# A change to a kernel

A Trainium2 kernel in raw Bass. Each change is traced through the code before it is run; then its result is given, and at the end why.

## The inputs

From the reference program:

~~~python
D_MODEL = 1024
BATCH = 1
SEQ = 512
DEPTH = 1
CHUNK = 64
D_MIX = D_MODEL
LRU_WIDTH = D_MIX // 4
LRU_HEADS = 4
LRU_HEAD_DIM = LRU_WIDTH // LRU_HEADS
CONV_WIDTH = 4
LRU_C = 8.0
FOX_WIDTH = D_MIX // 2
FOX_HEAD_DIM = 64
FOX_HEADS = FOX_WIDTH // FOX_HEAD_DIM
Q_BLOCK = 128
RWKV_WIDTH = D_MIX - LRU_WIDTH - FOX_WIDTH
RWKV_HEAD_DIM = 64
RWKV_HEADS = RWKV_WIDTH // RWKV_HEAD_DIM
DECAY_RANK = 32
AAA_RANK = 32
GATE_RANK = 64
N_GROUPS = 4
EXPERTS_PER_GROUP = 4
N_EXPERTS = N_GROUPS * EXPERTS_PER_GROUP
TOP_K = 2
D_EXPERT = 256
NORM_EPS = 1e-6
GN_EPS = 64e-5
LRU_COLS = 2 * LRU_WIDTH
FOX_COLS = 3 * FOX_WIDTH + FOX_HEADS
RWKV_COLS = 3 * RWKV_WIDTH + DECAY_RANK + AAA_RANK + GATE_RANK
D_IN = LRU_COLS + FOX_COLS + RWKV_COLS
DEPTH_2 = 2
CHUNK_2 = 128
RET_HEADS = 4
RET_QK_DIM = 128
RET_V_DIM = 256
RET_QK_WIDTH = RET_HEADS * RET_QK_DIM
RET_V_WIDTH = RET_HEADS * RET_V_DIM
GMLP_GROUPS = 4
GMLP_WIDTH = D_MODEL
GMLP_GROUP_DIM = GMLP_WIDTH // GMLP_GROUPS
def setup_inputs(seed=0):
    out = dict(first_inputs(seed))
    for name, value in second_inputs(seed + 1).items():
        if name != "x":
            out[name + "_2"] = value
    return out
def setup_inputs(seed=0):
    import zlib
    import numpy as np
    out = dict(_drawn_inputs(seed))
    spreads = {}
    factors = {'lru_ba': 8.0,
     'lru_bx': 8.0,
     'lru_norm_g': 3.165,
     'fox_qnorm_g': 3.039,
     'fox_knorm_g': 4.147,
     'fox_norm_g': 3.015,
     'rwkv_w2': 8.0,
     'rwkv_a0': 3.407,
     'rwkv_kk': 4.609,
     'rwkv_ka': 3.477,
     'rwkv_ln_g': 5.893,
     'rwkv_ln_b': 8.0,
     'norm2_g': 3.059,
     'router_gb': 3.899,
     'router_eb': 5.293,
     'b_ada_2': 3.19,
     'norm1_2': 8.0,
     'norm2_2': 6.185,
     'bs_gmlp_2': 4.513,
     'vnorm_gmlp_2': 28.388,
     'b_pool_2': 51.645,
     'pool_scale_2': 3.768,
     'final_norm_2': 7.975}
    for name, (base, spread) in spreads.items():
        noise = np.random.default_rng([zlib.crc32(name.encode()), seed]).standard_normal(out[name].shape)
        drawn = base * np.exp(spread * noise) if base else spread * noise
        out[name] = __import__('jax').numpy.asarray(drawn.astype(out[name].dtype))
    for name, factor in factors.items():
        out[name] = (out[name] * factor).astype(out[name].dtype)
    return out
~~~

## The kernel

This version passes the check below. Parts that the changes do not touch are left out, as marked.

~~~python
from contextlib import ExitStack, contextmanager
import concourse.bass as bass
import numpy as np
from concourse import mybir
F32 = mybir.dt.float32
F32R = mybir.dt.float32r
I32 = mybir.dt.int32
ALU = mybir.AluOpType
ACT = mybir.ActivationFunctionType
AX = mybir.AxisListType
P = 128
TOK = 512
TB = TOK // P
D = 1024
KT = D // P
SLAB_COLS = 256
SLAB = KT * SLAB_COLS
EPS = 1e-6
GN_EPS = 64e-5
IN1_PAIRS, OUT1_PAIRS = 6, 2
GROUPS, PER_GROUP = 4, 4
STAIRS = TB + GROUPS - 1
EXPERT_STEPS = STAIRS * PER_GROUP
MOE_SLABS = 3 * EXPERT_STEPS
MOE_RAW, MOE_W = 6, 4
LAYERS_AT = IN1_PAIRS + OUT1_PAIRS
LAYERS = 2
L_Q, L_K, L_V, L_G = 0, 1, 2, 4
L_VS, L_BR0, L_U, L_P, L_BR1 = 6, 8, 12, 14, 16
L_POOL, L_BR2 = 20, 21
L_WOUT, L_FF = 25, 27
FF_GROUPS = 4
LAYER_PAIRS = L_FF + 4 * FF_GROUPS
PAIRS = LAYERS_AT + LAYERS * LAYER_PAIRS
ADA_COLS = 48
ADA_RING = 6
ADA_EARLY = 28
CH = 64
NCH = TOK // CH
HEADS = 4
LOG_DECAY = -float(np.exp(np.float32(-0.5)))
WIN = (2, 4, 8, 16)
TWO_PI = 2.0 * float(np.pi)
RET_SCALE = float(np.float32(P) ** np.float32(-0.5))
def _places(sizes):
    out, at = {}, 0
    for name, n in sizes:
        out[name] = slice(at, at + n)
        at += n
    return out, at
V1, V1_COLS = _places([
    ("norm1", 8), ("conv_w", 8), ("conv_b", 2), ("lru_ba", 2), ("lru_bx", 2), ("lru_lambda", 2),
    ("lru_norm", 2), ("fox_fb", 1), ("fox_qn", 1), ("fox_kn", 1), ("fox_norm", 4), ("mu", 7),
    ("w0", 2), ("a0", 2), ("kk", 2), ("ka", 2), ("rk", 2), ("ln_g", 2), ("ln_b", 2), ("norm2", 8),
    ("c", 8), ("inv_freq", 1), ("sign", 1), ("final", 8), ("router_b", 20), ("router_w", 160), ("decay_k", 4),
    ("inv_count", 64), ("ranks", 4), ("blk_end", 3), ("blk_no", 3), ("step", STAIRS), ("step4", STAIRS),
    ("step12", STAIRS), ("slot", TB)])
V2, V2_COLS = _places([("norm1", 8), ("norm2", 8), ("vnorm", 8), ("b_pool", 8), ("pool_scale", 8)])
C1, C1_COLS = _places([
    ("gram", 512), ("x0", 128), ("x0t", 128), ("levels", 640), ("causal", 128),
    ("lora", 256), ("lru_wa", 256), ("lru_wx", 256), ("halves", 32)])
INVERSE_LEVELS = 5
def gate_slab(x, part):
    return x * 3 - 1 + part if x else part
def down_slab(x):
    return 3 * x + 4 if x < EXPERT_STEPS - 1 else MOE_SLABS - 1
def slab_use(q):
    for x in range(EXPERT_STEPS):
        for part in range(2):
            if gate_slab(x, part) == q:
                return x, part
        if down_slab(x) == q:
            return x, 2
class Steps:
    def __init__(self, eng, done):
        self.eng, self.done, self.n, self.own = eng, done, 0, 0
    def again(self, eng):
        self.eng = eng
        return self
    def __call__(self, ins, sem=None, value=None):
        if sem is None:
            self.own += 1
            ins.then_inc(self.done, 1)
            self.eng.wait_ge(self.done, self.n + self.own)
        else:
            ins.then_inc(sem, 1)
            self.eng.wait_ge(sem, value)
    @contextmanager
    def loop(self, count, steps):
        base = self.n + self.own
        with self.eng.Fori(0, count) as i:
            self.n, self.own = base + i * steps, 0
            yield i
            assert self.own == steps, (self.own, steps)
        self.n, self.own = base + count * steps, 0
def build(nc, t):
    with ExitStack() as whole:
        def sb(name, shape, dt=F32, ctx=whole):
            return ctx.enter_context(nc.sbuf_tensor("sb_" + name, shape, dt))
        def over(name, base, skip, shape, dt=F32):
            return nc.alloc_sbuf_tensor_at("sb_" + name, shape, dt, offset=nc.lookup_mloc(base).addr + 4 * skip)
        def sem(name):
            return whole.enter_context(nc.semaphore(name))
        lead = sb("lead", [P, 224])
        xT = sb("xT", [P, KT, TOK])
        h_hi = sb("h_hi", [P, KT, TOK], F32R)
        h_lo = sb("h_lo", [P, KT, TOK], F32R)
        raw = [sb(f"raw{j}", [P, SLAB]) for j in range(2)]
        w_hi = [sb(f"w_hi{j}", [P, SLAB], F32R) for j in range(2)]
        w_lo = [sb(f"w_lo{j}", [P, SLAB], F32R) for j in range(2)]
        T = sb("T", [P, 4, TOK])
        ident = sb("ident", [P, P])
        ones = sb("ones", [P, P])
        vec = sb("vec", [P, 512])
        mod = vec[:, V1_COLS:V1_COLS + ADA_COLS]
        pd = [whole.enter_context(nc.psum_tensor(f"pd{i}", [P, TOK], F32)) for i in range(4)]
        px = [whole.enter_context(nc.psum_tensor(f"px{i}", [P, TOK], F32)) for i in range(4)]
        raw_loaded = [sem(f"raw_loaded{j}") for j in range(2)]
        w_hi_ready = [sem(f"w_hi_ready{j}") for j in range(2)]
        w_lo_ready = [sem(f"w_lo_ready{j}") for j in range(2)]
        slab_done = [sem(f"slab_done{j}") for j in range(2)]
        slab_out = [sem(f"slab_out{j}") for j in range(2)]
        steps = {}
        loops_begun = sem("loops_begun")
        scalar_steps, vector_steps = sem("scalar_steps"), sem("vector_steps")
        x_loaded = [sem(f"x_loaded{n}") for n in range(4)]
        vec_loaded, out_stored = sem("vec_loaded"), sem("out_stored")
        ada_loaded = [sem(f"ada_loaded{n}") for n in range(ADA_RING)]
        ada_used, c_row_loaded, c_row_ready = sem("ada_used"), sem("c_row_loaded"), sem("c_row_ready")
        c_row_silu = sem("c_row_silu")
        norm_sq, norm_sum, norm_root = sem("norm_sq"), sem("norm_sum"), sem("norm_root")
        norm_added = sem("norm_added")
        norm_val, norm_hi, h_ready = sem("norm_val"), sem("norm_hi"), sem("h_ready")
        y_val, y_hi_ready, y_ready = sem("y_val"), sem("y_hi_ready"), sem("y_ready")
        def v1(name, i=0, rows=slice(0, P)):
            return vec[rows, V1[name].start + i:V1[name].start + i + 1]
        def inner(eng, count):
            eng.sem_inc(loops_begun, 1)
            return eng.Fori(0, count)
        def split(act, m, j):
            act.wait_ge(raw_loaded[j], 16 * m + 16)
            if not isinstance(m, int) or m > 0:
                act.wait_ge(slab_done[j], m)
            act.copy(w_hi[j][:], raw[j][:]).then_inc(w_hi_ready[j], 1)
        def split_next(act, m, j):
            split(act, m + j, 1 - j)
        def remainder(pool, m, j):
            pool.wait_ge(w_hi_ready[j], m + 1)
            pool.tensor_tensor(w_lo[j][:], raw[j][:], w_hi[j][:].bitcast(F32),
                               ALU.subtract).then_inc(w_lo_ready[j], 1)
        def slab_starts(pe, m, j):
            pe.wait_ge(w_lo_ready[j], m + 1)
            if not isinstance(m, int) or m > 0:
                pe.wait_ge(slab_out[j], m)
        def slab_rows(pe, m, j, hi, lo, ready=None):
            slab_starts(pe, m, j)
            for k in range(KT):
                if ready is not None:
                    pe.wait_ge(ready[0], ready[1] + k + 1)
                slab_piece(pe, j, k, hi, lo)
        def slab_piece(pe, j, k, hi, lo):
            for f in range(2):
                cols = slice(k * SLAB_COLS + f * P, k * SLAB_COLS + f * P + P)
                out = pd[2 * j + f][:]
                pe.matmul(out, w_hi[j][:, cols], hi[:, k], start=(k == 0), stop=False)
                pe.matmul(out, w_hi[j][:, cols], lo[:, k], start=False, stop=False)
                last = pe.matmul(out, w_lo[j][:, cols], hi[:, k], start=False, stop=(k == KT - 1))
            if k == KT - 1:
                last.then_inc(slab_done[j], 1)
        def slab_tokens(pe, m, j, hi, lo):
            slab_starts(pe, m, j)
            for b in range(TB):
                out = pd[2 * j + b // 2][:, (b % 2) * SLAB_COLS:(b % 2 + 1) * SLAB_COLS]
                toks = slice(b * P, (b + 1) * P)
                for k in range(KT):
                    cols = slice(k * SLAB_COLS, (k + 1) * SLAB_COLS)
                    pe.matmul(out, hi[:, k, toks], w_hi[j][:, cols], start=(k == 0), stop=False)
                    pe.matmul(out, lo[:, k, toks], w_hi[j][:, cols], start=False, stop=False)
                    last = pe.matmul(out, hi[:, k, toks], w_lo[j][:, cols], start=False,
                                     stop=(k == KT - 1))
            last.then_inc(slab_done[j], 1)
        def norm_squares(act, sq, parts):
            for n in parts:
                act.activation(sq[:, 2 * n:2 * n + 2], xT[:, 2 * n:2 * n + 2], ACT.Square).then_inc(norm_sq, 1)
        def norm_scalar(act, u, sq, shift=None, first=0):
            norm_squares(act, sq, range(first, 4))
            act.wait_ge(norm_sum, u + 1)
            act.activation(T[:, 0], px[0][:], ACT.Sqrt, bias=EPS, scale=1.0 / D).then_inc(norm_root, 1)
            for k in range(KT):
                act.wait_ge(norm_val, 8 * u + k + 1)
                if shift is None:
                    ins = act.copy(h_hi[:, k], sq[:, k])
                else:
                    ins = act.activation(h_hi[:, k], sq[:, k], ACT.Identity, bias=shift(k))
                ins.then_inc(norm_hi, 1)
        def norm_tensor(pe, u, sq):
            for n in range(4):
                pe.wait_ge(norm_sq, 4 * u + n + 1)
                for k in range(2 * n, 2 * n + 2):
                    last = pe.matmul(px[0][:], ones[:], sq[:, k], start=(k == 0), stop=(k == KT - 1))
            last.then_inc(norm_sum, 1)
        def norm_tail(pe, u, sq, added):
            pe.wait_ge(norm_added, added)
            for k in (0, 1):
                pe.matmul(px[0][:], ones[:], sq[:, k], start=(k == 0), stop=False)
            pe.wait_ge(norm_sq, 4 * u + 4)
            for k in (6, 7):
                last = pe.matmul(px[0][:], ones[:], sq[:, k], start=False, stop=(k == 7))
            last.then_inc(norm_sum, 1)
        def norm_add(dve, u, sq, added):
            for n in (1, 2):
                dve.wait_ge(norm_sq, 4 * u + n + 1)
                dve.tensor_tensor(sq[:, 0:2], sq[:, 0:2], sq[:, 2 * n:2 * n + 2], ALU.add).then_inc(norm_added, 1)
                dve.wait_ge(norm_added, added - 2 + n)
        def slabs_to_x(pe, m, hi, lo, ready, u, sq, added):
            for n in range(4):
                slab_rows(pe, m + n // 2, n % 2, hi, lo, ready if n == 0 else None)
            norm_tail(pe, u, sq, added)
        def slabs_to_x_scalar(act, m, sq, more=True):
            for n in range(4):
                if more or n < 3:
                    split_next(act, m + n // 2, n % 2)
                if n:
                    act.wait_ge(slab_out[(n - 1) % 2], m + (n - 1) // 2 + 1)
                    norm_squares(act, sq, [n - 1])
            act.wait_ge(slab_out[1], m + 2)
        def norm_vector(dve, v, u, sq, gain, shift=None):
            dve.wait_ge(norm_root, u + 1)
            v(dve.reciprocal(T[:, 1], T[:, 0]))
            for step in range(KT + 1):
                if step < KT:
                    dve.scalar_tensor_tensor(sq[:, step], xT[:, step], gain(step), T[:, 1], ALU.mult,
                                             ALU.mult).then_inc(norm_val, 1)
                if step == 0:
                    continue
                k = step - 1
                dve.wait_ge(norm_hi, 8 * u + k + 1)
                if shift is None:
                    ins = dve.tensor_tensor(h_lo[:, k], sq[:, k], h_hi[:, k].bitcast(F32), ALU.subtract)
                else:
                    ins = dve.scalar_tensor_tensor(h_lo[:, k], sq[:, k], shift(k),
                                                   h_hi[:, k].bitcast(F32), ALU.add, ALU.subtract)
                ins.then_inc(h_ready, 1)
            dve.wait_ge(h_ready, 8 * u + 8)
        ada_early = [over(f"ada_early{n}", h_hi if n < 4 else h_lo, n % 4 * D, [P, D])[:] for n in range(ADA_RING)]
        c_row = T[:, 2:4].rearrange("p a n -> p (a n)")
        def ada_load(sp, n, tiles):
            if n >= ADA_RING:
                sp.wait_ge(ada_used, n - ADA_RING + 1)
            sp.dma_start(tiles[n % ADA_RING], t["ada"][n]).then_inc(ada_loaded[n % ADA_RING], 16)
        def ada_dot(dve, at, slot, rounds, tiles, row, into):
            dve.wait_ge(ada_loaded[slot], 16 * rounds + 16)
            dve.tensor_tensor_reduce(tiles[slot], tiles[slot], row, 1.0, 0.0, ALU.mult, ALU.add,
                                     into).then_inc(ada_used, 1)
        Y = sb("Y", [P, KT, TOK])
        stage = ExitStack()
        M = sb("M", [P, 36, TOK], ctx=stage)
        fl = sb("fl", [P, TOK], ctx=stage)
        c1 = sb("c1", [P, C1_COLS], ctx=stage)
        blk = sb("blk", [P, P], ctx=stage)
        small = sb("small", [P, 64], ctx=stage)
        A = M[:, 0:8]
        B_dec, B_a, kk = M[:, 8:10], M[:, 10:12], M[:, 12:14]
        cum = M[:, 14:16]
        G = M[:, 4:20]
        g_out, bonus = M[:, 20:22], M[:, 22:24]
        QR = M[:, 24:28].rearrange("p (a b) n -> p a b n", a=2)
        b_s, k_s = M[:, 28:30], M[:, 30:32]
        CT, YS = b_s, k_s
        v_tok = M[:, 32:34].rearrange("p a (b c) -> p (a b) c", b=2)
        k_tok = M[:, 34:36].rearrange("p a (b c) -> p (a b) c", b=2)
        b_tok = M[:, 2:4].rearrange("p a (b c) -> p (a b) c", b=2)
        OT = M[:, 28:30]
        X, XT = Y[:, 0:4], Y[:, 4:8]
        S_old, W_sb, U_sb, S_bd = T[:, 0, 0:256], T[:, 1, 0:256], T[:, 1, 256:512], T[:, 2, 0:256]
        d_end = small[:, 0:16].rearrange("p (a b) -> p a b", a=2)
        lru_x, lru_g = M[:, 0:2], M[:, 30:32]
        xc, lr, li, la, lb, lh = (M[:, n:n + 2] for n in (6, 8, 10, 12, 14, 16))
        q_raw, k_att = M[:, 24:28], M[:, 2:6]
        v_att = M[:, 32:36]
        o_att = M[:, 28:32]
        sq_att = Y[:, 2:6]
        qk_rstd = T[0:16, 3]
        spread = Y[0:16, 0:2].rearrange("p a n -> p (a n)")
        fl_a, fl_b = Y[0:8, 0], Y[0:8, 1]
        probs, probsT = M[:, 6:10], M[:, 10:14]
        def qz(h):
            return M[:, 18 + h] if h < 6 else M[:, h - 6]
        maskneg = c1[:, C1["causal"]]
        def cc(name):
            return c1[:, C1[name]]
        def item(h, b):
            return b * HEADS + h
        stage_sems = []
        def stage_sem(name):
            stage_sems.append(nc.alloc_semaphore(name=name))
            return stage_sems[-1]
        c_loaded = stage_sem("c_loaded")
        shifted, lora_in, lora_w, lora_a, lora_g = (stage_sem(n) for n in (
            "shifted", "lora_in", "lora_w", "lora_a", "lora_g"))
        dec_out, gate_a, gate_g = stage_sem("dec_out"), stage_sem("gate_a"), stage_sem("gate_g")
        kk_raw, kk_sq, kk_sum, kk_root = stage_sem("kk_raw"), stage_sem("kk_sq"), stage_sem("kk_sum"), stage_sem("kk_root")
        bonus_in, bonus_sum, cum_ready, prev_ready = (stage_sem(n) for n in (
            "bonus_in", "bonus_sum", "cum_ready", "prev_ready"))
        decays, scaled = stage_sem("decays"), stage_sem("scaled")
        tr_done, tr_out = stage_sem("tr_done"), stage_sem("tr_out")
        gram_done, gram_out, x0_out, x0_ready = (stage_sem(n) for n in (
            "gram_done", "gram_out", "x0_out", "x0_ready"))
        ct_ready, ct_x, ct_x_out, x_ct_x, x_next = (stage_sem(n) for n in (
            "ct_ready", "ct_x", "ct_x_out", "x_ct_x", "x_next"))
        seq_w, seq_w_out, seq_u, seq_u_out, seq_s, seq_s_out, seq_o, seq_o_out = (stage_sem(n) for n in (
            "seq_w", "seq_w_out", "seq_u", "seq_u_out", "seq_s", "seq_s_out", "seq_o", "seq_o_out"))
        ln_mean, ln_cen, ln_sq, ln_var, ln_root, y_rwkv = (stage_sem(n) for n in (
            "ln_mean", "ln_cen", "ln_sq", "ln_var", "ln_root", "y_rwkv"))
        lru_xc, lru_gates, lru_acts, lru_sqrt_in, lru_b, lru_val, lru_sq, lru_sum, lru_root, y_lru = (
            stage_sem(n) for n in ("lru_xc", "lru_gates", "lru_acts", "lru_sqrt_in", "lru_b", "lru_val",
                             "lru_sq", "lru_sum", "lru_root", "y_lru"))
        lru_gelu = stage_sem("lru_gelu")
        qk_inv, qk_spread = stage_sem("qk_inv"), stage_sem("qk_spread")
        qk_sq, qk_sum, qk_root, qk_ready, fl_soft, negc_ready = (stage_sem(n) for n in (
            "qk_sq", "qk_sum", "qk_root", "qk_ready", "fl_soft", "negc_ready"))
        sc_done, sc_max, sc_exp, sc_prob, sc_tr, sc_tr_out, sc_pv, pair_out = (stage_sem(n) for n in (
            "sc_done", "sc_max", "sc_exp", "sc_prob", "sc_tr", "sc_tr_out", "sc_pv", "pair_out"))
        fox_sq, fox_sum, fox_root, y_fox, fl_in = (stage_sem(n) for n in (
            "fox_sq", "fox_sum", "fox_root", "y_fox", "fl_in"))
        UNITS = [(h, qb) for h in range(8) for qb in range(TB)]
        mixers = ExitStack()
        block = mixers.enter_context(nc.Block())
        @block.sync
        def _(sp):
            for n in range(4):
                sp.dma_start(xT[:, 2 * n:2 * n + 2], t["x"][:, 2 * n:2 * n + 2]).then_inc(x_loaded[n], 16)
            sp.dma_start(ones[:], t["ones"]).then_inc(vec_loaded, 16)
            sp.dma_start(vec[:, 0:V1_COLS], t["vec1"]).then_inc(vec_loaded, 16)
            for j in range(2):
                sp.dma_start(raw[j][:], t["slabs"][j]).then_inc(raw_loaded[j], 16)
            sp.dma_start(c1[:], t["c1"]).then_inc(c_loaded, 16)
            sp.dma_start(blk[:], t["blk"]).then_inc(c_loaded, 16)
            sp.dma_start(ident[:], t["ident"]).then_inc(c_loaded, 16)
            with sp.Fori(1, IN1_PAIRS + 1) as m:
                for j in range(2):
                    sp.wait_ge(w_lo_ready[j], m)
                    sp.dma_start(raw[j][:], t["slabs"][bass.ds(2 * m + j, 1)]).then_inc(raw_loaded[j], 16)
            for j in range(2):
                sp.wait_ge(slab_done[j], IN1_PAIRS)
            for n in range(ADA_EARLY):
                ada_load(sp, n, ada_early)
        @block.gpsimd
        def _(pool):
            pool.memset(fl[:], 0.0).then_inc(fl_in, 1)
            with pool.Fori(0, IN1_PAIRS) as m:
                for j in range(2):
                    remainder(pool, m, j)
            remainder(pool, IN1_PAIRS, 0)
            pool.wait_ge(c_row_silu, 1)
            pool.wait_ge(y_lru, 2)
            pool.wait_ge(qk_ready, 8)
            pool.tensor_copy(c_row, c1[:, 0:D]).then_inc(c_row_ready, 1)
        @block.tensor
        def _(pe):
            pe.wait_ge(vec_loaded, 32)
            norm_tensor(pe, 0, M[:, 0:8])
            for m in range(2):
                for j in range(2):
                    slab_rows(pe, m, j, h_hi, h_lo, (h_ready, 0) if m + j == 0 else None)
            def pieces(m, j, first, count):
                if first == 0:
                    slab_starts(pe, m, j)
                for k in range(first, first + count):
                    slab_piece(pe, j, k, h_hi, h_lo)
            pieces(2, 0, 0, 4)
            pe.wait_ge(c_loaded, 48)
            pe.wait_ge(lora_in, 1)
            lora = cc("lora")
            for n, (rows, done) in enumerate(((slice(0, 32), lora_w), (slice(32, 64), lora_a))):
                for j in range(2):
                    last = pe.matmul(px[2 * n + j][:], lora[rows, j * P:(j + 1) * P], T[rows, 3],
                                     start=True, stop=True)
                last.then_inc(done, 1)
            pieces(2, 0, 4, 2)
            pe.wait_ge(dec_out, 2)
            for j in range(2):
                last = pe.matmul(px[j][:], lora[64:128, j * P:(j + 1) * P], T[64:128, 3],
                                 start=True, stop=True)
            last.then_inc(lora_g, 1)
            pieces(2, 0, 6, 2)
            pe.wait_ge(gate_a, 2)
            for j in range(2):
                pe.wait_ge(kk_sq, j + 1)
                pe.matmul(px[2 + j][:], blk[:], T[:, j], start=True, stop=True).then_inc(kk_sum, 1)
            pieces(2, 1, 0, 4)
            pe.wait_ge(gate_g, 2)
            for j in range(2):
                pe.wait_ge(bonus_in, j + 1)
                pe.matmul(px[j][:], blk[:], bonus[:, j], start=True, stop=True).then_inc(bonus_sum, 1)
            pieces(2, 1, 4, 4)
            pe.wait_ge(scaled, 2)
            n = 0
            for src in (A[:, 4:6], k_s, b_s):
                for j in range(2):
                    if n >= 4:
                        pe.wait_ge(tr_out, n - 3)
                    for b in range(TB):
                        last = pe.transpose(px[n % 4][:, b * P:(b + 1) * P], src[:, j, b * P:(b + 1) * P],
                                            ident[:])
                    last.then_inc(tr_done, 1)
                    n += 1
            pe.wait_ge(tr_out, 6)
            for b in range(TB):
                toks = slice(b * P, (b + 1) * P)
# ... lines 411 to 424 left out
                def first_product(b):
                    pe.wait_ge(ct_ready, 4 * lv + b + 1)
                    for h in range(HEADS):
                        s = slice(h * P, (h + 1) * P)
                        last = pe.matmul(pd[b % 2][:, s], CT[:, b % 2, s], X[:, b, s], start=True, stop=True)
                    last.then_inc(ct_x, 1)
                def second_products(b):
                    pe.wait_ge(ct_x_out, 4 * lv + b + 1)
                    if b >= 2:
                        pe.wait_ge(x_next, 4 * lv + b - 1)
                    for h in range(HEADS):
                        s = slice(h * P, (h + 1) * P)
                        pe.matmul(px[2 * (b % 2)][:, s], XT[:, b, s], YS[:, b % 2, s], start=True, stop=True)
                        last = pe.matmul(px[2 * (b % 2) + 1][:, s], YS[:, b % 2, s], XT[:, b, s],
                                         start=True, stop=True)
                    last.then_inc(x_ct_x, 1)
# ... lines 441 to 513 left out
            for j in range(2):
                pe.wait_ge(lru_sq, j + 1)
                last = pe.matmul(px[1][:], ones[:], T[:, j], start=(j == 0), stop=(j == 1))
            last.then_inc(lru_sum, 1)
            pe.wait_ge(qk_inv, 1)
# ... lines 519 to 530 left out
            def scores(n):
                h, qb = UNITS[n]
                if n >= 3:
                    pe.wait_ge(sc_exp, n - 2)
                keys = (qb + 1) * P
                out = pd[n % 3]
                pe.matmul(out[:, 0:keys], qz(h)[:, qb * P:(qb + 1) * P], k_att[:, h // 2, 0:keys],
                          start=True, stop=False)
                pe.matmul(out[:, keys - P:keys], ident[:], maskneg, start=False, stop=False)
                pe.matmul(out[:, 0:keys], ident[:, h:h + 1].to_broadcast([P, P]), fl[:, 0:keys],
                          start=False, stop=True).then_inc(sc_done, 1)
            def turn(n):
                h, qb = UNITS[n]
                pe.wait_ge(sc_prob, n + 1)
                if n >= 2:
                    pe.wait_ge(sc_tr_out, n - 1)
                for b in range(qb + 1):
                    last = pe.transpose(px[n % 2][:, b * P:(b + 1) * P], probs[:, n % 4, b * P:(b + 1) * P],
                                        ident[:])
                last.then_inc(sc_tr, 1)
            def weigh(n):
                h, qb = UNITS[n]
                pair, rows = h // 2, slice(64 * (h % 2), 64 * (h % 2) + 64)
                pe.wait_ge(sc_tr_out, n + 1)
                if pair >= 2 and h % 2 == 0 and qb == 0:
                    pe.wait_ge(pair_out, pair - 1)
                for b in range(qb + 1):
                    last = pe.matmul(px[2 + pair % 2][rows, qb * P:(qb + 1) * P],
                                     v_att[:, b, h * 64:(h + 1) * 64], probsT[:, n % 4, b * P:(b + 1) * P],
                                     start=(b == 0), stop=(b == qb), skip_group_check=True)
                last.then_inc(sc_pv, 1)
# ... lines 562 to 568 left out
            for k in range(4):
                pe.wait_ge(fox_sq, k + 1)
                last = pe.matmul(px[0][:], ones[:], sq_att[:, k], start=(k == 0), stop=(k == 3))
            last.then_inc(fox_sum, 1)
        @block.scalar
# ... lines 574 to 582 left out
            def store(m, j, dst):
                act.wait_ge(slab_done[j], m + 1)
                for f in range(2):
                    last = act.copy(dst[:, f], pd[2 * j + f][:])
                last.then_inc(slab_out[j], 1)
# ... lines 588 to 721 left out
            def copy_turned(n):
                keys = (UNITS[n][1] + 1) * P
                act.wait_ge(sc_tr, n + 1)
                if n >= 4:
                    act.wait_ge(sc_pv, n - 3)
                act.copy(probsT[:, n % 4, 0:keys], px[n % 2][:, 0:keys]).then_inc(sc_tr_out, 1)
            def pair_store(pair):
                act.wait_ge(sc_pv, 8 * pair + 8)
                act.copy(o_att[:, pair], px[2 + pair % 2][:]).then_inc(pair_out, 1)
# ... lines 731 to 750 left out
        def _(dve):
# ... lines 752 to 766 left out
            for j in range(2):
                for c in range(NCH):
                    s = slice(c * CH, (c + 1) * CH)
                    last = dve.tensor_tensor_scan(cum[:, j, s], ones[:, 0:CH], B_dec[:, j, s], 0.0,
                                                  ALU.mult, ALU.add)
                v(last, cum_ready, j + 1)
# ... lines 773 to 795 left out
            for b in range(TB):
                for h in range(HEADS):
                    i = item(h, b)
                    dve.wait_ge(gram_done, i + 1)
                    v(dve.tensor_tensor(G[:, i], px[i % 2][:], cc("gram"), ALU.mult), gram_out, i + 1)
                four = lambda ap: ap.unsqueeze(1).to_broadcast([P, HEADS, P])
                tiles = lambda ap: ap.rearrange("p (a b) -> p a b", a=HEADS)
                by_head = X[:, b].rearrange("p (j u n) -> p j u n", j=2, u=2)
                for u in range(2):
                    ins = dve.tensor_tensor(by_head[:, :, u], px[2 + u][:, 0:256].rearrange("p (j n) -> p j n", j=2),
                                            cc("x0").unsqueeze(1).to_broadcast([P, 2, P]), ALU.mult)
                v(ins, x0_out, b + 1)
                v(dve.tensor_tensor(tiles(XT[:, b]), G[:, 4 * b:4 * b + 4, 0:P], four(cc("x0t")), ALU.mult))
# ... lines 809 to 811 left out
            with dve.Fori(0, INVERSE_LEVELS) as lv:
                def mask(b):
                    m = levels[:, bass.ds(lv * P, P)].unsqueeze(1).to_broadcast([P, HEADS, P])
                    v(dve.tensor_tensor(tiles(CT[:, b % 2]), G[:, 4 * b:4 * b + 4, 0:P], m, ALU.mult),
                      ct_ready, 4 * lv + b + 1)
                def update(b):
                    dve.wait_ge(x_ct_x, 4 * lv + b + 1)
                    dve.tensor_tensor(X[:, b], X[:, b], px[2 * (b % 2)][:], ALU.subtract)
                    v(dve.tensor_tensor(XT[:, b], XT[:, b], px[2 * (b % 2) + 1][:], ALU.subtract),
                      x_next, 4 * lv + b + 1)
# ... lines 822 to 892 left out
            v(dve.tensor_copy(spread.rearrange("p (h n) -> p h n", n=CH),
                              ident[0:16, 0:16].unsqueeze(2).to_broadcast([16, 16, CH])))
            dve.wait_ge(qk_root, 1)
            v(dve.reciprocal(qk_rstd, qk_rstd), qk_inv, 1)
# ... lines 897 to 945 left out
        V, QK, MG = (sb(n, [P, KT, TOK]) for n in ("V", "QK", "MG"))
        O = Y
# ... lines 948 to 953 left out
        MOD = V2_COLS
        GAIN = V2_COLS + ADA_COLS
        rt = T[:, 3]
        def flat(tile):
            return tile.rearrange("p a n -> p (a n)")
# ... lines 959 to 1007 left out
        def lv_(i):
            return lay[:, i:i + 1]
        Y_LAYERS, Y_PER_LAYER = KT, 5 * KT + 8 * FF_GROUPS
        Y_G, Y_U, Y_PIN, Y_POUT, Y_MG, Y_FF = (KT * n for n in range(6))
        VAL_LAYERS, VAL_PER_LAYER = 0, 3 * KT + 8 * FF_GROUPS
        VAL_G, VAL_U, VAL_POUT, VAL_FF = (KT * n for n in range(4))
        def y_scalar(act, m, j, func, n, yb, vb):
            act.wait_ge(slab_done[j], m + 1)
            act.wait_ge(y_ready, yb + 2 * n - 2)
            tj = 2 * j
            for f in range(2):
                ins = act.activation(T[:, tj + f], pd[2 * j + f][:], func)
            ins.then_inc(slab_out[j], 1)
            for f in range(2):
                act.wait_ge(y_val, vb + 2 * n + f + 1)
                act.copy(y_hi[:, bass.ds(2 * n + f, 1)], T[:, tj + f:tj + f + 1]).then_inc(y_hi_ready, 1)
# ... lines 1024 to 1036 left out
        def round_scalar(act, src, yb):
            for k in range(KT):
                act.copy(y_hi[:, k], src[:, k]).then_inc(y_hi_ready, 1)
        def round_vector(dve, src, yb):
            for k in range(KT):
                dve.wait_ge(y_hi_ready, yb + k + 1)
                dve.tensor_tensor(y_lo[:, k], src[:, k], y_hi[:, k].bitcast(F32), ALU.subtract).then_inc(y_ready, 1)
            dve.wait_ge(y_ready, yb + KT)
        def add_to_x(dve, v, m, j, tile, gate=None):
            dve.wait_ge(slab_done[j], m + 1)
            for f in range(2):
                to = xT[:, bass.ds(tile + 2 * j + f, 1)]
                bank = pd[2 * j + f][:].unsqueeze(1)
                if gate is None:
                    ins = dve.tensor_tensor(to, bank, to, ALU.add)
                else:
                    ins = dve.scalar_tensor_tensor(to, bank, lay[:, bass.ds(gate + tile + 2 * j + f, 1)], to,
                                                   ALU.mult, ALU.add)
            ins.then_inc(slab_out[j], 1)
            dve.wait_ge(slab_out[j], m + 1)
# ... lines 1057 to 1059 left out
        def _(sp):
# ... lines 1061 to 1063 left out
            def load(m):
                for j in range(2):
                    sp.wait_ge(w_lo_ready[j], m)
                    sp.dma_start(raw[j][:], t["slabs"][bass.ds(2 * m + j, 1)]).then_inc(raw_loaded[j], 16)
# ... lines 1068 to 1091 left out
            def layer_loads(l, first):
                L = LAYERS_AT + LAYER_PAIRS * l
# ... lines 1094 to 1109 left out
        def _(pool):
            remainder(pool, IN1_PAIRS, 1)
            for j in range(2):
                remainder(pool, IN1_PAIRS + 1, j)
            pool.wait_ge(logits, 1)
            pool.wait_ge(h_ready, 2 * KT)
            pool.memset(acc, 0.0).then_inc(acc_zero, 1)
            with pool.Fori(LAYERS_AT, PAIRS) as m:
                for j in range(2):
                    remainder(pool, m, j)
            remainder(pool, PAIRS, 0)
        @block.tensor
        def _(pe):
# ... lines 1123 to 1125 left out
            def logit_piece(k):
                pe.wait_ge(norm_val, KT + k + 1)
                for b in range(TB):
                    last = pe.matmul(px[1][:, 20 * b:20 * b + 20], MG[:, k, blocks[b]], router_w[:, k],
                                     start=(k == 0 and b == 0), stop=(k == KT - 1), skip_group_check=True)
                if k == KT - 1:
                    last.then_inc(logits, 1)
            def turn_h(k):
                pe.wait_ge(h_ready, KT + k + 1)
                for n, src in ((2 * k, h_hi), (2 * k + 1, h_lo)):
                    if n >= 4:
                        pe.wait_ge(ht_out, n - 3)
                    for b in range(TB):
                        last = pe.matmul(pd[n % 4][:, blocks[b]], src[:, k, blocks[b]], ident_r,
                                         start=True, stop=True)
                    last.then_inc(ht_done, 1)
# ... lines 1142 to 1153 left out
            for d in range(1, TB):
                pe.matmul(px[2][:, 4 * d:16], ones[:], one_hot[:, 0:16 - 4 * d], start=False, stop=False,
                          skip_group_check=True)
            pe.wait_ge(group_sum, 1)
            ranks = px[2][:, 0:16].rearrange("p (b g) -> p b g", b=TB)
            for d in range(1, GROUPS):
                last = pe.matmul(ranks[:, :, d:4], ones[:], group_tot[:, 0:4 - d].unsqueeze(1).to_broadcast(
                    [P, TB, 4 - d]), start=False, stop=False, skip_group_check=True)
            last.then_inc(ranked_all, 1)
            for d in range(GROUPS):
                last = pe.matmul(px[0][:, d:4], ones[:], group_tot[:, 0:4 - d], start=(d == 0),
                                 stop=(d == GROUPS - 1), skip_group_check=True)
            last.then_inc(counted, 1)
# ... lines 1167 to 1178 left out
            for b in range(TB):
                last = pe.matmul(px[3][:, blocks[b]], small2[:, 60 + b:61 + b].to_broadcast([P, P]), ident[:],
                                 start=True, stop=True)
            last.then_inc(pos_turned, 1)
# ... lines 1183 to 1189 left out
            def hidden_in(i):
                if i == 0:
                    return h_hi[:, :, 0:P], h_lo[:, :, 0:P]
                return sorted_blk[i % 2][:, 0], sorted_blk[i % 2][:, 1]
            def slab_wait(q):
                pe.wait_ge(moe_lo, q + 1)
# ... lines 1196 to 1216 left out
            def turn_hidden(x):
                pe.wait_ge(moe_hid, x + 1)
                if x >= 2:
                    pe.wait_ge(moe_hT_lo, x - 1)
                else:
                    pe.wait_ge(weight_ready, 1)
                for f in range(2):
                    last = pe.transpose(px[x % 2][:, f * P:(f + 1) * P], gated[x % 2][:, f * P:(f + 1) * P], ident[:])
                last.then_inc(moe_turned, 1)
# ... lines 1226 to 1243 left out
            def put_back(f, b):
                for src in (acc_hi, acc_lo):
                    last = pe.matmul(banks[f][:], src[:, b * D + f * P:b * D + (f + 1) * P], back[:, b],
                                     start=(b == 0 and src is acc_hi), stop=(b == TB - 1 and src is acc_lo))
                return last
# ... lines 1249 to 1272 left out
            with pe.Fori(0, LAYERS) as l:
                L = LAYERS_AT + LAYER_PAIRS * l
                yb = Y_LAYERS + Y_PER_LAYER * l
                def rows(at, hi, lo, ready=None):
                    for n in range(4):
                        slab_rows(pe, L + at + n // 2, n % 2, hi, lo, ready if n == 0 else None)
                def branch(at, y_at):
                    with inner(pe, 4) as i:
                        slab_rows(pe, L + at + i, 0, h_hi, h_lo)
                        pe.wait_ge(y_ready, yb + y_at + KT)
                        slab_rows(pe, L + at + i, 1, y_hi, y_lo)
# ... lines 1284 to 1294 left out
                def head_norm(h):
                    for et in range(2):
                        pe.wait_ge(ret_sq, 8 * l + 2 * h + et + 1)
                        last = pe.matmul(px[2][:], ones[:], T[:, et], start=(et == 0), stop=(et == 1))
                    last.then_inc(ret_sum, 1)
                for h in range(HEADS):
# ... lines 1301 to 1344 left out
                def mix(k):
                    if k >= 4:
                        pe.wait_ge(mixed_out, 8 * l + k - 3)
                    for c in range(TB):
                        last = pe.matmul(px[k % 4][:, c * P:(c + 1) * P], V_tok[:, c, k * P:(k + 1) * P],
                                         w_sgu[:, (k // 2) * P:(k // 2 + 1) * P], start=True, stop=True)
                    last.then_inc(mixed, 1)
# ... lines 1352 to 1377 left out
                def up_down(q, last_group=False):
                    at = L + L_FF + 4 * q
                    for n in range(4):
                        slab_rows(pe, at + n // 2, n % 2, h_hi, h_lo, (h_ready, 8 * (2 * l + 3)) if n == 0 else None)
                    down_ready = (y_ready, yb + Y_FF + 8 * q)
                    if last_group:
                        slabs_to_x(pe, at + 2, y_hi, y_lo, down_ready, 4 + 2 * l, O, 4 * l + 6)
                    else:
                        for n in range(4):
                            slab_rows(pe, at + 2 + n // 2, n % 2, y_hi, y_lo, down_ready if n == 0 else None)
# ... lines 1388 to 1391 left out
        def _(act):
# ... lines 1393 to 1398 left out
            def moe_split(q):
                act.wait_ge(moe_loaded[q % MOE_RAW], 16 * (q // MOE_RAW) + 16)
                if q >= MOE_W:
                    act.wait_ge(moe_used, q - MOE_W + 1)
                elif q < 2:
                    act.wait_ge(slab_done[q], LAYERS_AT)
                act.copy(moe_w_hi[q % MOE_W], moe_raw[q % MOE_RAW]).then_inc(moe_hi, 1)
# ... lines 1406 to 1409 left out
            def keep_turned(n):
                act.wait_ge(ht_done, n + 1)
                dst = (ht_hi, ht_lo)[n % 2][:, :, (n // 2) * P:(n // 2 + 1) * P]
                act.copy(dst, pd[n % 4][:].rearrange("p (b n) -> p b n", b=TB)).then_inc(ht_out, 1)
# ... lines 1414 to 1475 left out
            with a.loop(LAYERS, TB) as l:
                L = LAYERS_AT + LAYER_PAIRS * l
# ... lines 1478 to 1489 left out
                def plain(m, j, k, func=ACT.Copy, scale=1.0, split_yet=True):
                    if split_yet:
                        split_next(act, m, j)
                    act.wait_ge(slab_done[j], m + 1)
                    for f in range(2):
                        ins = act.activation(QK[:, k + f], pd[2 * j + f][:], func, scale=scale)
                    ins.then_inc(slab_out[j], 1)
# ... lines 1497 to 1510 left out
                def round_value(k, yo, vo):
                    act.wait_ge(y_val, vb + vo + k + 1)
                    act.copy(y_hi[:, k], O[:, k]).then_inc(y_hi_ready, 1)
                def branch_gate(m):
                    split_next(act, m, 0)
                    act.wait_ge(slab_done[0], m + 1)
                    act.wait_ge(slab_out[1], m)
                    act.activation(T[:, 0], pd[0][:], ACT.Sigmoid)
                    act.activation(T[:, 1], pd[1][:], ACT.Sigmoid).then_inc(slab_out[0], 1)
                    split_next(act, m, 1)
                def branch(at):
                    with inner(act, 4) as i:
                        branch_gate(L + at + i)
# ... lines 1524 to 1526 left out
                def head_norm(h):
                    act.wait_ge(ret_sum, 4 * l + h + 1)
                    act.activation(T[:, 2], px[2][:], ACT.Sqrt, bias=EPS, scale=1.0 / 256).then_inc(ret_root, 1)
                    for et in range(2):
                        round_value(2 * h + et, Y_G, VAL_G)
# ... lines 1532 to 1608 left out
                def up_down(q, last_group=False):
                    at = L + L_FF + 4 * q
                    with inner(act, 2) as i:
                        for j in range(2):
                            split_next(act, at + i, j)
                            y_scalar(act, at + i, j, ACT.Relu, 2 * i + j, yb + Y_FF + 8 * q, vb + VAL_FF + 8 * q)
                    if last_group:
                        slabs_to_x_scalar(act, at + 2, O)
                    else:
                        for n in range(4):
                            split_next(act, at + 2 + n // 2, n % 2)
# ... lines 1620 to 1631 left out
        def _(dve):
# ... lines 1633 to 1643 left out
            GL = rt[:, 0:16].rearrange("p (b g) -> p b g", b=TB)
            EL = rt[:, 16:80].rearrange("p (n e) -> p n e", e=4)
# ... lines 1646 to 1649 left out
            dve.wait_ge(logits, 1)
            v(dve.tensor_tensor(GL, lg[:, :, 0:4], rb[:, 0:4].unsqueeze(1).to_broadcast([P, TB, 4]), ALU.add))
            mx = rt[:, 80:84]
            v(dve.tensor_reduce(mx, GL, AX.X, ALU.max))
            v(dve.tensor_tensor(GL, GL, mx.unsqueeze(2).to_broadcast([P, TB, 4]), ALU.subtract))
            key = rt[:, 116:132].rearrange("p (b g) -> p b g", b=TB)
            one_hot = rt[:, 96:112].rearrange("p (b g) -> p b g", b=TB)
            v(dve.scalar_tensor_tensor(key, GL, -2.0 ** -25, wts("ranks", 4).unsqueeze(1).to_broadcast([P, TB, 4]),
                                       ALU.is_ge, ALU.mult))
            v(dve.tensor_reduce(rt[:, 84:88], key, AX.X, ALU.max))
            v(dve.tensor_tensor(one_hot, key, rt[:, 84:88].unsqueeze(2).to_broadcast([P, TB, 4]), ALU.is_equal),
              group_ready, 1)
            v(dve.tensor_reduce(rt[:, 112:116], rt[:, 96:112].rearrange("p (b g) -> p g b", b=TB), AX.X, ALU.add),
              group_sum, 1)
            v(dve.tensor_tensor(rt[:, 16:80].rearrange("p (b n) -> p b n", b=TB), lg[:, :, 4:20],
                                rb[:, 4:20].unsqueeze(1).to_broadcast([P, TB, 16]), ALU.add))
            slot_no = small2[:, 60:64]
            dve.wait_ge(ranked_all, 1)
# ... lines 1668 to 1673 left out
            v(dve.tensor_reduce(emx, EL, AX.X, ALU.max))
            v(dve.tensor_tensor(EL, EL, emx.unsqueeze(2).to_broadcast([P, 4 * TB, 4]), ALU.subtract), r_exp_in, 1)
            dve.wait_ge(counted, 1)
            cuts = r_tmp[:, 0:9].rearrange("p (b g) -> p b g", b=TB - 1)
            r_blk = r_tmp[:, 9:12]
            v(dve.tensor_tensor(cuts, wts("blk_end", 3).unsqueeze(2).to_broadcast([P, TB - 1, GROUPS - 1]),
                                px[0][:, 0:3].unsqueeze(1).to_broadcast([P, TB - 1, GROUPS - 1]), ALU.is_ge))
            v(dve.tensor_reduce(r_blk, cuts, AX.X, ALU.add))
            v(dve.tensor_tensor(r_blk, r_blk, wts("blk_no", 3), ALU.add))
            past = rt[:, 148:148 + 3 * STAIRS].rearrange("p (i b) -> p i b", b=TB - 1)
            v(dve.tensor_tensor(past, wts("step", STAIRS).unsqueeze(2).to_broadcast([P, STAIRS, TB - 1]),
                                r_blk.unsqueeze(1).to_broadcast([P, STAIRS, TB - 1]), ALU.is_gt))
            b_no = r_tmp[:, 12:12 + STAIRS]
            v(dve.tensor_reduce(b_no, past, AX.X, ALU.add))
# ... lines 1688 to 1692 left out
            def moe_rest(q):
                dve.wait_ge(moe_hi, q + 1)
                dve.tensor_tensor(moe_w_lo[q % MOE_W], moe_raw[q % MOE_RAW], moe_w_hi[q % MOE_W].bitcast(F32),
                                  ALU.subtract).then_inc(moe_lo, 1)
# ... lines 1697 to 1700 left out
            v(dve.reciprocal(mx, mx))
            v(dve.tensor_tensor(one_hot, one_hot, mx.unsqueeze(2).to_broadcast([P, TB, 4]), ALU.mult))
            n = 4 * TB
            rk, cmp = rt[:, 180:244].rearrange("p (n e) -> p n e", e=4), rt[:, 400:448]
# ... lines 1705 to 1717 left out
            v(dve.tensor_tensor(rt[:, 256:320].rearrange("p (n e) -> p n e", e=4), EL,
                                emx.unsqueeze(2).to_broadcast([P, 4 * TB, 4]), ALU.mult), comb_ready, 1)
            dve.wait_ge(weight_mm, 1)
            v(dve.tensor_copy(weight, px[0][:, 0:64]), weight_ready, 1)
# ... lines 1722 to 1726 left out
            def add_pair(i):
                dve.wait_ge(moe_used, down_slab(PER_GROUP * i + PER_GROUP - 1) + 1)
                if i:
                    dve.wait_ge(moe_acc, i)
                at = dve.value_load(acc_at[0:1, i:i + 1], min_val=0, max_val=D * (TB - 1))
                for n in range(2):
                    to = acc[:, bass.ds(at + n * TOK, TOK)]
                    ins = dve.tensor_tensor(to, pd[2 + n][:], to, ALU.add)
                ins.then_inc(moe_acc, 1)
# ... lines 1736 to 1780 left out
            with v.loop(LAYERS, LAYER_VECTOR_STEPS) as l:
                L = LAYERS_AT + LAYER_PAIRS * l
# ... lines 1783 to 1807 left out
                def head_norm(h):
                    dve.wait_ge(ret_root, 4 * l + h + 1)
                    v(dve.reciprocal(T[:, 2], T[:, 2]))
                    for et in range(2):
                        last = dve.tensor_tensor(O[:, 2 * h + et], O[:, 2 * h + et], T[:, 2], ALU.mult)
                    v(last)
                    dve.wait_ge(slab_out[h % 2], L + L_G + h // 2 + 1)
                    for f in range(2):
                        dve.tensor_tensor(O[:, 2 * h + f], O[:, 2 * h + f], QK[:, 4 * f + h],
                                          ALU.mult).then_inc(y_val, 1)
                    remainders(range(2 * h, 2 * h + 2), yb + Y_G)
                def remainders(tiles, y_at, lo=y_lo, hi=y_hi, src=O):
                    for k in tiles:
                        dve.wait_ge(y_hi_ready, y_at + k + 1)
                        dve.tensor_tensor(lo[:, k], src[:, k], hi[:, k].bitcast(F32),
                                          ALU.subtract).then_inc(y_ready, 1)
                    dve.wait_ge(y_ready, y_at + k + 1)
                by_chunk = lambda ap: ap.rearrange("p (c n) -> p c n", c=TB)
                for h in range(HEADS):
                    dec = lambda ap: ap[:, h * P:(h + 1) * P].unsqueeze(1).to_broadcast([P, TB, P])
                    if h:
                        dve.wait_ge(ret_out, 4 * l + h)
# ... lines 1830 to 1860 left out
                dve.wait_ge(sgu_loaded, 48 * l + 48)
                v(dve.tensor_tensor(by_chunk(w_sgu), by_chunk(w_sgu), tri.unsqueeze(1).to_broadcast([P, TB, P]),
                                    ALU.mult), sgu_w, l + 1)
                dve.wait_ge(vs_root, l + 1)
# ... lines 1865 to 1870 left out
                for k in range(KT):
                    if k % 2 == 0:
                        dve.wait_ge(slab_out[(k // 2) % 2], L + L_U + k // 4 + 1)
                    dve.wait_ge(mixed, 8 * l + k + 1)
                    bias = b_sgu[:, (k // 2) * P:(k // 2 + 1) * P].unsqueeze(1).to_broadcast([P, TB, P])
                    v(dve.scalar_tensor_tensor(by_chunk(T[:, 2 + k % 2]), by_chunk(px[k % 4][:]), lv_(16 + k), bias,
                                               ALU.mult, ALU.add), mixed_out, 8 * l + k + 1)
# ... lines 1878 to 1882 left out
                for g, w in enumerate(WIN):
                    p = QK[:, 2 * g:2 * g + 2]
                    cur, d, n = p, 1, 0
                    while d < w:
# ... lines 1887 to 1889 left out
                        cur, d, n = nxt, 2 * d, n + 1
                    count = vec[:, V1["inv_count"]][:, 16 * g:16 * g + 16].unsqueeze(1).to_broadcast([P, 2, 16])
                    dve.scalar_tensor_tensor(O[:, 2 * g:2 * g + 2, 16:TOK], cur[:, :, 16:TOK], 1.0 / w,
                                             p[:, :, 16:TOK], ALU.mult, ALU.subtract)
# ... lines 1894 to 1904 left out
                        def scaled_value(tile, f):
                            k = 4 * j + 2 * gi + f
                            return dve.tensor_scalar(tile, tile, lv_(24 + k), lv_(32 + k), ALU.add, ALU.mult)
# ... lines 1908 to 1920 left out
                def mod_dots(q, first, count):
                    for n in range(first, first + count):
                        ada_dot(dve, None, n % ADA_RING, 2 * FF_GROUPS * (l + 1) + 2 * q + n // ADA_RING, ada_late,
                                c_row_late, mod_part[:, n:n + 1])
# ... lines 1925 to 1951 left out
def feature_tiles(a):
    return np.ascontiguousarray(np.asarray(a).reshape(-1, P).T)
def slabs_of(w):
    n = w.shape[1] // SLAB_COLS
    return w.reshape(KT, P, n, SLAB_COLS).transpose(2, 1, 0, 3).reshape(n, P, SLAB)
def constants():
    s, q = np.arange(P)[:, None], np.arange(P)[None, :]
    same = s // CH == q // CH
    before, upto = (same & (s < q)).astype(np.float32), (same & (s <= q)).astype(np.float32)
# ... lines 1961 to 1978 left out
    return {
# ... lines 1980 to 1982 left out
        "inv_count": np.broadcast_to(inv_count, (P, 64)), "tri": (s <= q).astype(f),
        "swap": (q == (s + half) % P).astype(f), "ident": np.eye(P, dtype=f), "ones": np.ones((P, P), f),
        "blk": same.astype(f)}
ROUND = 12582912.0
TURN_PARTS = (6.28125, 0.0019350051879882812, float(2 * np.pi - 6.28125 - 0.0019350051879882812))
PI_BELOW = 3.1415925
DECAY_CHUNK = constants()["decay_chunk"]
LAYER_VECTOR_STEPS = 52
def lay_out(inputs):
# ... lines 1992 to 2025 left out
    def put(name, x):
        vec1[:, V1[name]] = x
# ... lines 2028 to 2063 left out
    return {
# ... lines 2065 to 2070 left out
        "b_sgu": np.ascontiguousarray(a["bs_gmlp_2"].reshape(LAYERS, 4 * P)),
        "decays": k["decays"], "tri": k["tri"], "swap": k["swap"], "ident": k["ident"], "ones": k["ones"],
        "blk": k["blk"]}
def kernel(**inputs):
# ... lines 2075 to 2078 left out
    for name, x in lay_out(inputs).items():
        arrays[f"in_{name}"] = np.ascontiguousarray(x)
        t[name] = nc.dram_tensor(f"in_{name}", x.shape, mybir.dt.from_np(x.dtype), kind="ExternalInput").ap()
    t["out"] = nc.dram_tensor("out_0", (P, KT, TOK), F32, kind="ExternalOutput").ap()
# ... lines 2083 to 2087 left out
~~~

## The check

Each version is built for the chip and then run in the instruction-level simulator with its race detector on. The run must end, and the outputs must be finite and agree with the reference within bounds. A version can fail by a data race, a semaphore race, a deadlock, NaN or inf, wrong values, a read of memory that it has not written, or a refusal by the build. The simulator fills memory that was never written with NaN and refuses most reads of bytes that still belong to an earlier tile.

## Change 1, to the kernel above

~~~diff
--- before.py
+++ after.py
@@ -199,6 +199,10 @@
                 for k in range(2 * n, 2 * n + 2):
                     last = pe.matmul(px[0][:], ones[:], sq[:, k], start=(k == 0), stop=(k == KT - 1))
             last.then_inc(norm_sum, 1)
+            busy_wait(pe, sq)
+        def busy_wait(pe, sq):
+            for n in range(6):
+                pe.matmul(px[2][:], ones[:], sq[:, 7], start=True, stop=True)
         def norm_tail(pe, u, sq, added):
             pe.wait_ge(norm_added, added)
             for k in (0, 1):
@@ -207,6 +211,7 @@
             for k in (6, 7):
                 last = pe.matmul(px[0][:], ones[:], sq[:, k], start=False, stop=(k == 7))
             last.then_inc(norm_sum, 1)
+            busy_wait(pe, sq)
         def norm_add(dve, u, sq, added):
             for n in (1, 2):
                 dve.wait_ge(norm_sq, 4 * u + n + 1)
~~~

### Trace

1. The hunks.
 - Hunk 1, end of `norm_tensor`: after the `norm_sum` increment it calls the new `busy_wait(pe, sq)`. That helper issues six matmuls into `px[2][:]`, with `ones[:]` stationary and `sq[:, 7]` moving, `start=True, stop=True`, and no semaphore.
 - Hunk 2, end of `norm_tail`: the same call after its own `norm_sum` increment.
 - No tile, semaphore or count is new.

2. Operand legality. `ones` is F32 [128,128]. `sq[:, 7]` is [128,512], F32 in unit 0, where `sq` is `M[:, 0:8]`. The output `px[2]` is [128,512] F32, which is 2048 bytes, exactly one bank. The existing `pe.matmul(px[0][:], ones[:], sq[:, k], ...)` has the same shapes. `busy_wait` is defined in `build` before any engine body calls it. Space does not grow.

3. Are the bytes of `sq[:, 7]` written before the read? In `norm_tensor(pe, 0, M[:, 0:8])`, n=0 waits `norm_sq` >= 1, n=1 waits 2, n=2 waits 3 and n=3 waits 4. Square number 3 writes `sq[:, 6:8]` and brings `norm_sq` to 4. The new reads follow that wait, so the bytes are initialised. In `norm_tail`, `pe.wait_ge(norm_sq, 4 * u + 4)` does the same.

4. Does `px[2]` lose a value or collide with a reader? In unit 0 nothing has used the bank before. The next writers are the lora matmuls, `px[2 * n + j]` with n=1, j=0, on the same engine. The Trainium skill's TensorE page says matmuls start and complete in program order, so the lora results land last. Their reader waits on `lora_a`, incremented after them. In the layers, `px[2]` is written again by `head_norm` with `start=(et == 0)`. Some earlier readers of the bank are in omitted lines, so every later use is not settled, but unit 0's bank use closes on the printed order.

5. Semaphore counts. `last.then_inc(norm_sum, 1)` sits on the k=7 matmul and is still issued once per unit. The six new matmuls increment nothing. ACT's `act.wait_ge(norm_sum, u + 1)` sees 1 in unit 0, as before. No wait can starve, and no increment is duplicated.

6. Who overwrites `sq[:, 7]`, and does that writer wait for the new readers? The chain in unit 0 is:
 - PE: the k=7 matmul completes, `norm_sum` = 1. The new matmuls come after this increment.
 - ACT: waits `norm_sum` >= 1, takes Sqrt into `T[:, 0]`, `norm_root` = 1.
 - DVE: `dve.wait_ge(norm_root, u + 1)`, then reciprocal into `T[:, 1]`.
 - DVE step 0: `scalar_tensor_tensor(sq[:, step], ...)` writes `sq[:, 0]`, `norm_val` = 1.
 - DVE step 1: writes `sq[:, 1]`, then waits `norm_hi` >= 1.
 - DVE step 4: writes `sq[:, 4]`, then waits `norm_hi` >= 4.
 - DVE step 6: writes `sq[:, 6]`, then waits `norm_hi` >= 6.
 - DVE step 7: writes `sq[:, 7]`.
 Before the change, the only PE reader of tile 7 carried the increment, so this write came after it. Now six more readers of that tile come after the increment.

7. Can another edge from PE reach DVE before step 7? `norm_hi` is incremented by ACT copies or Identity activations, which wait only on `norm_val`, a DVE semaphore. Those waits tie DVE and ACT together and never include PE progress beyond `norm_sum`. PE's next instructions are `slab_rows`: their first `slab_done` increment needs `h_ready` up to 8, and `h_ready` = 8 comes in step 8, after the write of tile 7. No PE completion after the busy matmuls can therefore be waited for before that write. Time probably separates them, since seven DVE/ACT rounds pass while six matmuls run, but time is not an ordering. The read of `sq[:, 7]` and the DVE write of `sq[:, 7]` are unordered.

8. `norm_tail`. After `norm_sum`, `norm_vector` with `sq` = `O` writes `O[:, 7]` by the same chain, so the same gap repeats in the layers. The `norm_add` writes touch only `sq[:, 0:2]` and do not meet tile 7.

9. Weighing. Operands, initialisation, semaphore counts and unit 0's use of `px[2]` hold. The values would likely be unaffected, since the busy product is discarded. The missing order on `sq[:, 7]` exists on every schedule, already in the first norm, and a race detector that follows semaphores should report PE's read against DVE's write. The forecast is a data race; the residual chance of a pass is that the detector judges by simulated overlap.

Verdict before the run: it fails with a data race (chance of passing: 12 in 100).

### Result

The version failed with a data race.

~~~text
RaceCondition: Single-core race (core 0)
WRITE(sb_M) without proper synchronization with prior op READ(sb_M) which is PE instruction #14, but this WRITE is only synchronized with PE instructions through #8.
Prior Instruction I-186 :  PE Matmult out=[dt.float32@px2_set:[[512, 128], [1, 512]]] in=[dt.float32@sb_M_set+3584:[[18432, 128], [1, 512]], dt.float32@sb_ones_set:[[128, 128], [1, 128]]] start_tensor_calc=True stop_tensor_calc=True tile_size=(128, 128) tile_position=(0, 0) 
Current Instruction I-2239 : DVE TensorScalarPtr out=[dt.float32@sb_M_set+3584:[[18432, 128], [1, 512]]] in=[dt.float32@sb_xT_set+3584:[[4096, 128], [1, 512]], dt.float32@sb_vec_set+7:[[512, 128], [1, 1]], dt.float32@sb_T_set+512:[[2048, 128], [1, 512]]] op0=AluOpType.mult reverse0=False op1=AluOpType.mult reverse1=False apply_transpose=False is_tensor_scalar_addr=False is_scalar_tensor_tensor=True is_tensor_tensor_scan=False negate_second_output=False  update:S[norm_val]++1
~~~

## Trying a fix

Step 7 found it: I-186 is a busy matmul reading `sq[:, 7]` in `sb_M`; DVE's I-2239 overwrites it, ordered only through PE #8, not #14. Step 8 names the same slip in `norm_tail`. The repair needs a moving operand no later instruction rewrites: `ones`.

~~~diff
--- before.py
+++ after.py
@@ -200,8 +200,9 @@
                     last = pe.matmul(px[0][:], ones[:], sq[:, k], start=(k == 0), stop=(k == KT - 1))
             last.then_inc(norm_sum, 1)
-            busy_wait(pe, sq)
-        def busy_wait(pe, sq):
+            busy_wait(pe)
+        def busy_wait(pe):
             for n in range(6):
-                pe.matmul(px[2][:], ones[:], sq[:, 7], start=True, stop=True)
+                pe.matmul(px[2][:].rearrange("p (b n) -> p b n", b=TB), ones[:],
+                          ones[:].unsqueeze(1).to_broadcast([P, TB, P]), start=True, stop=True)
         def norm_tail(pe, u, sq, added):
             pe.wait_ge(norm_added, added)
@@ -212,5 +213,5 @@
                 last = pe.matmul(px[0][:], ones[:], sq[:, k], start=False, stop=(k == 7))
             last.then_inc(norm_sum, 1)
-            busy_wait(pe, sq)
+            busy_wait(pe)
         def norm_add(dve, u, sq, added):
             for n in (1, 2):
~~~

The six matmuls keep their place and their 512 output columns, but read only `ones`, loaded before the `vec_loaded` wait and used as a constant at the printed places. No count or space changes. The broadcast operand has the form already used with `group_tot`. The remaining risk is `px[2]`: an earlier reader in a left-out line might not be ordered before a later unit's busy matmuls. The printed readers appear ordered through `norm_sq` or `y_ready`, so a pass is likely. Chance of passing: 85 in 100.

The patched version passed the check.

The run confirms that the version with `ones` as moving operand passes; the patched version was not run on a chip. The patch cures the fault by removing the shared read, adds no wait, and keeps six matmuls of 512 output columns after both printed `norm_sum` increments. It gives up only `sq[:, 7]` as data. The `norm_tail` hunk was not tested alone, and the forecast on `px[2]` readers rested partly on left-out lines.

## Why change 1 failed

The rule, from the message and the code: a semaphore increment on a compute instruction covers that instruction and earlier compute instructions on that engine, so a reader issued after it needs another edge before its bytes are overwritten by another engine or a DMA. Before the change, the last PE reader of tile 7 carried the `norm_sum` increment itself.

For the named pair a chip should not be harmed: only the filler read could change, and its product in `px[2]` is replaced by the lora matmuls with `start=True` before the reader that, by step 4, waits for `lora_a`. That reader is in the left-out lines, and this is not run on a chip.

The trace in hindsight. Steps 6 and 7 decided it: the new readers follow the `norm_sum` increment, and no later PE edge reaches DVE before step 7 of its loop.

Step 7 of the trace is false in "seven DVE/ACT rounds pass". Before that write DVE makes six `norm_hi` waits, for 1 to 6; seven is the number of earlier tile writes, 0 to 6.

The result settles the doubt whether the detector follows semaphores. Step 8's repeat in the layers rests partly on left-out callers, and the first report does not reach it. In the patched version the filler matmuls no longer read tile 7 in either place; the only PE read of it left there is the k=7 matmul that carries `norm_sum`. Its pass settles for the simulator the later `px[2]` uses that step 4 left open.

To carry over. When instructions are added after the one that carries a completion increment, check who overwrites what they read. If the added readers are compute instructions and that writer is another engine or a DMA, check whether it waits, directly or through other engines, for an increment on the last added reader or on a later compute instruction or drain of the same engine, even if the result is discarded.
